# A change to a kernel

A Trainium2 kernel in raw Bass. Each change is traced through the code before it is run; then its result is given, and at the end why.

## The inputs

From the reference program:

~~~python
D_MODEL = 1024
BATCH = 1
SEQ = 512
DEPTH = 2
N_MIXERS = 2
N_POOL_LAYERS = (DEPTH + 1) // 2
N_SSM_LAYERS = DEPTH // 2
RMS_EPS = 1e-5
POOL_WINDOWS = (2, 4, 8, 16)
N_POOL_GROUPS = len(POOL_WINDOWS)
POOL_GROUP = D_MODEL // N_POOL_GROUPS
SSM_EXPAND = 2
D_INNER = SSM_EXPAND * D_MODEL
HEAD_DIM = 64
N_HEADS = D_INNER // HEAD_DIM
N_GROUPS = 4
HEADS_PER_GROUP = N_HEADS // N_GROUPS
D_STATE = 128
CONV_K = 4
CHUNK = 128
CONV_DIM = D_INNER + 2 * N_GROUPS * D_STATE
IN_PROJ_DIM = D_INNER + CONV_DIM + N_HEADS
D_FF = 4 * D_MODEL
kernel_name = "pool_ssd_interleaved_hybrid"
_drawn_inputs = setup_inputs
def setup_inputs(seed: int = 0) -> dict:
    key = jax.random.key(seed)
    ks = jax.random.split(key, 20)
    f32 = jnp.float32
    nrm = lambda k, shape, scale: jax.random.normal(k, shape, f32) * scale
    x = jax.random.normal(ks[0], (BATCH, SEQ, D_MODEL), f32)
    norm_mix_g = 1.0 + nrm(ks[1], (DEPTH, D_MODEL), 0.05)
    norm_mlp_g = 1.0 + nrm(ks[2], (DEPTH, D_MODEL), 0.05)
    pool_w = nrm(ks[3], (N_POOL_LAYERS, N_POOL_GROUPS, POOL_GROUP, POOL_GROUP), POOL_GROUP ** -0.5)
    pool_b = nrm(ks[4], (N_POOL_LAYERS, D_MODEL), 0.02)
    pool_scale = 0.5 + nrm(ks[5], (N_POOL_LAYERS, D_MODEL), 0.05)
    ssm_w_in = nrm(ks[6], (N_SSM_LAYERS, D_MODEL, IN_PROJ_DIM), D_MODEL ** -0.5)
    ssm_conv_w = nrm(ks[7], (N_SSM_LAYERS, CONV_K, CONV_DIM), CONV_K ** -0.5)
    ssm_conv_b = nrm(ks[8], (N_SSM_LAYERS, CONV_DIM), 0.02)
    dt0 = jnp.exp(jax.random.uniform(ks[9], (N_SSM_LAYERS, N_HEADS), f32)
                  * (math.log(0.1) - math.log(0.001)) + math.log(0.001))
    ssm_dt_bias = dt0 + jnp.log(-jnp.expm1(-dt0))
    ssm_a_log = jnp.log(jax.random.uniform(ks[10], (N_SSM_LAYERS, N_HEADS), f32, 1.0, 16.0))
    ssm_d = 1.0 + nrm(ks[11], (N_SSM_LAYERS, N_HEADS), 0.1)
    ssm_norm_g = 1.0 + nrm(ks[12], (N_SSM_LAYERS, D_INNER), 0.05)
    ssm_w_out = nrm(ks[13], (N_SSM_LAYERS, D_INNER, D_MODEL), D_INNER ** -0.5)
    mlp_w1 = nrm(ks[14], (DEPTH, D_MODEL, D_FF), D_MODEL ** -0.5)
    mlp_w2 = nrm(ks[15], (DEPTH, D_FF, D_MODEL), D_FF ** -0.5)
    final_g = 1.0 + nrm(ks[16], (D_MODEL,), 0.05)
    return {"x": x, "norm_mix_g": norm_mix_g, "norm_mlp_g": norm_mlp_g,
            "pool_w": pool_w, "pool_b": pool_b, "pool_scale": pool_scale,
            "ssm_w_in": ssm_w_in, "ssm_conv_w": ssm_conv_w, "ssm_conv_b": ssm_conv_b,
            "ssm_dt_bias": ssm_dt_bias, "ssm_a_log": ssm_a_log, "ssm_d": ssm_d,
            "ssm_norm_g": ssm_norm_g, "ssm_w_out": ssm_w_out,
            "mlp_w1": mlp_w1, "mlp_w2": mlp_w2, "final_g": final_g}
def setup_inputs(seed=0):
    import zlib
    import numpy as np
    out = dict(_drawn_inputs(seed))
    spreads = {}
    factors = {'pool_b': 4.522, 'ssm_conv_b': 3.929}
    for name, (base, spread) in spreads.items():
        noise = np.random.default_rng([zlib.crc32(name.encode()), seed]).standard_normal(out[name].shape)
        drawn = base * np.exp(spread * noise) if base else spread * noise
        out[name] = __import__('jax').numpy.asarray(drawn.astype(out[name].dtype))
    for name, factor in factors.items():
        out[name] = (out[name] * factor).astype(out[name].dtype)
    return out
~~~

## The kernel

This version passes the check below. Parts that the changes do not touch are left out, as marked.

~~~python
from contextlib import ExitStack
import concourse.bass as bass
from concourse import mybir
from concourse.alu_op_type import AluOpType as ALU
F32 = mybir.dt.float32
F32R = mybir.dt.float32r
BF16 = mybir.dt.bfloat16
ACT = mybir.ActivationFunctionType
P = 128
TOK = 512
D_MODEL = 1024
KD = D_MODEL // P
D_FF = 4096
WINDOWS = (2, 4, 8, 16)
REACH = 16
HEADS, HD, GROUPS, CHUNKS, CONV_K = 32, 64, 4, 4, 4
HPG = HEADS // GROUPS
GT = HPG * HD // P
D_INNER = HEADS * HD
CONVS = GT + 2
EPS = 1e-5
N_SOFT = 7
U_POOL = 0
U_MLP0 = 2
BLK = 16
U_SSM = U_MLP0 + 64
U_GROUP = U_SSM + 7
PER_GROUP = GT + CONVS
U_OUT = U_SSM + 1 + 4 * PER_GROUP
U_MLP1 = U_OUT + 16
UNITS = U_MLP1 + 64
A_MLP0 = 2
A_SSM = A_MLP0 + 48
A_OUT = A_SSM + 1 + 4 * PER_GROUP
A_MLP1 = A_OUT + 16
COLS = {}
_at = 0
for _name, _n in (("g0", 8), ("g1", 8), ("g2", 8), ("g3", 8), ("gf", 8), ("pool_b", 8),
                  ("pool_scale", 8), ("conv_w", 96), ("conv_b", 24), ("norm_g", 16), ("skip", 16),
                  ("dt_bias", 32), ("a_log", 32)):
    COLS[_name] = _at
    _at += _n
N_PARAMS = _at
CHUNK_AFTER = {2:0,4:1,6:2,8:3}
CHUNK_AFTER_LAST = {2: 0, 4: 1, 5: 2, 6: 3}
T_GATE, T_SQ, T_NORM = 0, 1, (5, 6)
def tok_after(last):
    return 0
def build(nc, xt, x_tok, pooling, weights, params, consts, out_t):
    ctx = ExitStack()
    with ctx:
        sem = lambda name: ctx.enter_context(nc.semaphore(name))
        at = [nc.sbuf_base + 63 & ~63]
        def sb(name, shape, dtype=F32, offset=None):
            size = 4
            for n in shape[1:]:
                size *= n
            where = at[0] if offset is None else offset
            if offset is None:
                at[0] += size + 31 & ~31
            t = nc.alloc_sbuf_tensor_at(name, shape, dtype, offset=where)
            return t, where
        h, _ = sb("residual", [P, KD, TOK])
        xhi, _ = sb("x_hi", [P, KD, TOK], F32R)
        xhi_f = xhi[:, :, :].bitcast(F32)
        xlo, o_xlo = sb("x_lo", [P, KD, TOK], F32R)
        hg, _ = sb("scaled_residual", [P, KD, TOK], F32, o_xlo)
        act_hi, o_hi = sb("act_hi", [P, BLK, TOK], F32R)
        act_hi_f = act_hi[:, :, :].bitcast(F32)
        act_lo, o_lo = sb("act_lo", [P, BLK, TOK], F32R)
        yx, _ = sb("y_accumulated", [P, BLK, TOK], F32, o_lo)
        zs, _ = sb("z_silu", [P, BLK, TOK], F32, o_hi)
        xact, _ = sb("x_conv", [P, GT, TOK], F32, o_hi + 12 * TOK * 4)
        xn, _ = sb("x_token", [P, CHUNKS, D_MODEL], F32, o_hi)
        junk, _ = sb("x_token_squares", [P, D_MODEL], F32, o_lo)
        pools, _ = sb("pooling_matrices", [P, len(WINDOWS), 2 * (P + REACH)], F32, o_lo + 4 * D_MODEL)
        zeros, _ = sb("zeros", [P, TOK], BF16, o_lo + 4 * D_MODEL + 8 * len(WINDOWS) * (P + REACH))
        raw, _ = sb("w_raw", [P, 2, 1024])
        whi, _ = sb("w_hi", [P, 2, 1024], F32R)
        whi_f = whi[:, :, :].bitcast(F32)
        wlo, _ = sb("w_lo", [P, 2, 1024], F32R)
        prm, _ = sb("params", [P, N_PARAMS])
        cst, _ = sb("constants", [P, 3 * P])
        ones, upper, ident = (cst[:, i * P:(i + 1) * P] for i in range(3))
        r_tok, _ = sb("rstd_token", [P, CHUNKS])
        bias, _ = sb("pool_bias", [P, KD])
        tmp, _ = sb("tmp", [P, 2, TOK])
        sq, o_sq = sb("squares", [P, GT, TOK])
        ssq, _ = sb("square_sum", [P, TOK])
        rstd, _ = sb("rstd", [P, TOK])
        pre, _ = sb("conv_in", [P, CONV_K - 1 + TOK])
        bf, _ = sb("b_feature", [P, TOK])
        cf, _ = sb("c_feature", [P, GROUPS, TOK])
        xdt, _ = sb("x_dt", [P, CHUNKS, TOK])
        bt, _ = sb("b_token", [P, CHUNKS, P])
        cbm, _ = sb("cb_masked", [P, CHUNKS, P])
        dec, _ = sb("x_dt_decayed", [P, 2, TOK])
        mbuf, _ = sb("m", [P, 2, HPG * P])
        e2, _ = sb("decay_in", [P, 2, GT, P])
        state, _ = sb("state", [P, TOK])
        ytmp, _ = sb("y_tmp", [P, TOK])
        rg, _ = sb("group_rstd", [P, TOK])
        hd4 = [P, CHUNKS, HEADS]
        dtx, _ = sb("dt_x", hd4)
        neg_abs, _ = sb("dt_neg_abs", hd4)
        ex, _ = sb("dt_exp", hd4)
        mx, _ = sb("dt_max", hd4)
        rc, _ = sb("dt_rc", hd4)
        ser, _ = sb("dt_series", hd4)
        s2, _ = sb("dt_s2", hd4)
        dt_t, _ = sb("dt_token", hd4)
        adt, _ = sb("a_dt", hd4)
        exp_a, _ = sb("exp_a", [P, HEADS])
        cum, _ = sb("cumulated", [P, 2, CHUNKS * HEADS])
        acs_t = cum[:, 0, :]
        dend, _ = sb("decay_to_end", [P, CHUNKS * HEADS])
        cd, _ = sb("chunk_decay", [P, CHUNKS * HEADS])
        diag = sq[:, GT - 1, :]
        acs_f, _ = sb("a_cs_feature", [HEADS, TOK], F32, o_sq)
        eacs_f, _ = sb("exp_a_cs_feature", [HEADS, TOK], F32, o_sq + TOK * 4)
        assert at[0] <= nc.sbuf_usable_end, (at[0], nc.sbuf_usable_end)
        acs_dram = nc.dram_tensor("acs_scratch", [GROUPS, CHUNKS, HPG, P], F32).ap()
        eacs_dram = nc.dram_tensor("eacs_scratch", [GROUPS, CHUNKS, HPG, P], F32).ap()
        bank = [ctx.enter_context(nc.psum_tensor(f"bank{i}", [P, TOK], F32)) for i in range(8)]
        acc = bank[0:2]
        XT_BANK = (bank[2], bank[4], bank[5], bank[6])
        b_misc, b_yd, b_yo, b_st, b_stat = bank[3], bank[4], bank[5], bank[6], bank[7]
        x_landed = [sem(f"x_landed{m}") for m in range(KD)]
        xtok_landed = [sem(f"x_token_landed{c}") for c in range(CHUNKS)]
        pools_landed = sem("pooling_matrices_landed")
        sum_ready = sem("x_sums_ready")
        tok_mean = sem("x_mean_ready")
        tok_root = sem("x_root_ready")
        xn_ready = sem("x_token_normed")
        zeros_ready = sem("zeros_ready")
        mix_ready = sem("mix_ready")
        bias_ready = sem("pool_bias_ready")
        biased = sem("x_biased")
        biased_pool = sem("x_biased_pool")
        params_landed = sem("params_landed")
        consts_landed = sem("consts_landed")
        raw_landed = [sem("raw_landed0"), sem("raw_landed1")]
        hi_ready = sem("w_hi_ready")
        lo_ready = sem("w_lo_ready")
        wt_used = sem("w_used")
        acc_drained = sem("acc_drained")
        pool_added = sem("pool_added")
        h_done = sem("h_done")
        pooled_hi = sem("pooled_hi_ready")
        pooled_lo = sem("pooled_lo_ready")
        xhi_ready = sem("x_hi_ready")
        xlo_ready = sem("x_lo_ready")
        sq_ready = sem("sq_ready")
        ssq_added = sem("ssq_added")
        stat_ready = sem("stat_ready")
        stat_drained = sem("stat_drained")
        sqrt_done = sem("sqrt_done")
        inverted = sem("token_rstd_ready")
        recip_done = sem("recip_done")
        diag_ready = sem("rstd_diagonal_ready")
        spread_ready = sem("rstd_spread")
        pads_clear = sem("pads_clear")
        chain = sem("dve_chain")
        hid_sq_ready = sem("hidden_square_ready")
        hid_hi_ready = sem("hidden_hi_ready")
        hid_lo_ready = sem("hidden_lo_ready")
        conv_step = sem("conv_step")
        conv_ready = sem("conv_ready")
        silu_done = sem("silu_done")
        skip_ready = sem("skip_ready")
        dtt_ready = sem("dt_transposed")
        dt_na = sem("dt_neg_abs_ready")
        dt_exp = sem("dt_exp_ready")
        adt_ready = sem("adt_ready")
        cum_ready = sem("cum_ready")
        acsf_ready = sem("acs_f_ready")
        dend_in = sem("decay_exponent_ready")
        decays = sem("decays_ready")
        scratch = sem("scratch_written")
        tok_ready = sem("token_major_ready")
        xdt_ready = sem("x_dt_ready")
        cbm_ready = sem("cb_ready")
        bt_ready = sem("b_token_ready")
        dec_ready = sem("dec_ready")
        m_landed = [sem("m_landed0"), sem("m_landed1")]
        e_landed = [sem("e_landed0"), sem("e_landed1")]
        seg_step = sem("segment_step")
        seg_ready = sem("segment_ready")
        exp_done = sem("exp_done")
        m_ready = sem("m_ready")
        yd_ready = sem("y_diag_ready")
        yo_ready = sem("y_off_ready")
        st_ready = sem("state_ready")
        y_step = sem("y_step")
        y_done = sem("y_done")
        h_step = sem("state_step")
        state_ready = sem("state_updated")
        gated = sem("gated")
        yn_ready = sem("y_normed")
        yhi_ready = sem("y_hi_ready")
        ylo_ready = sem("y_lo_ready")
        hg_ready = sem("scaled_ready")
        out_ready = sem("out_ready")
        out_ready_pool = sem("out_ready_pool")
        out_written = sem("out_written")
        def col(name, i, n=1):
            return prm[:, bass.ds(COLS[name] + i, n)]
        prep_from = [None, None, (h_done, 8), (acc_drained, A_OUT + 8), (h_done, 24)]
        gains = ["g0", "g1", "g2", "g3", "gf"]
        sq_base = [None, 0, 8, 32, 40]
        add_base = [None, 1, 10, 31, 40]
        stat_of = [None, 0, 1, 6, 7]
        SSM_SQ, SSM_ADD, SSM_STAT = 16, 18, 2
        block = ctx.enter_context(nc.Block())
        @block.sync
        def _(sp):
            def load_weights(c, r=0):
                if c >= 2:
                    sp.wait_ge(lo_ready, 2 * (c - 1) + 2 * r)
                sp.dma_start(raw[:, c % 2, :], weights[bass.ds(c + r, 1), :, :].rearrange("a p n -> (a p) n")
                             ).then_inc(raw_landed[c % 2], 16)
            def load_acs(g, c):
                sp.dma_start(mbuf[:, c % 2, :],
                             acs_dram[bass.ds(g, 1), c, :, :].rearrange("g h t -> g (h t)")
                             .to_broadcast([P, HPG * P])).then_inc(m_landed[c % 2], 16)
            def load_exp_acs(g, c):
                heads = eacs_dram[bass.ds(g, 1), c, :, :].rearrange("g (i two) t -> g two i t", two=2)
                for half in range(2):
                    sp.dma_start(e2[64 * half:64 * half + 64, c % 2, :, :],
                                 heads[:, half, :, :].to_broadcast([64, GT, P])).then_inc(e_landed[c % 2], 16)
            for c in range(CHUNKS):
                sp.dma_start(xn[:, c, :], x_tok[c, :, :]).then_inc(xtok_landed[c], 16)
            load_weights(0)
            for m in range(KD):
                if m == 2:
                    load_weights(1)
                sp.dma_start(h[:, m, :], xt[m, :, :]).then_inc(x_landed[m], 16)
            sp.dma_start(cst[:, :], consts).then_inc(consts_landed, 16)
            with sp.Fori(0, (U_GROUP - 1) // 2 - 1) as i:
                load_weights(2, 2 * i)
                load_weights(3, 2 * i)
            load_weights(U_GROUP - 1)
            load_weights(U_GROUP)
            sp.wait_ge(acsf_ready, 1)
            sp.wait_ge(decays, 3)
            for g in range(GROUPS):
# ... lines 247 to 295 left out
        def _(act):
            act.dma_start(pools[:, :, :], pooling).then_inc(pools_landed, 16)
            act.dma_start(prm[:, :], params).then_inc(params_landed, 16)
            def round_half(c, half, r=0):
                if isinstance(r, int) and c + r >= UNITS:
                    return
                if half == 0:
                    act.wait_ge(raw_landed[c % 2], 16 * (c // 2 + 1) + 8 * r)
                if c >= 2:
                    act.wait_ge(wt_used, 2 * (c - 2) + half + 1 + 2 * r)
                part = slice(512 * half, 512 * half + 512)
                act.activation(whi[:, c % 2, part], raw[:, c % 2, part], ACT.Copy).then_inc(hi_ready, 1)
            def round_weights(c, r=0):
                round_half(c, 0, r)
                round_half(c, 1, r)
            def square(m, slot):
                act.activation(sq[:, slot, :], h[:, bass.ds(m, 1), :].rearrange("p a t -> p (a t)"),
                               ACT.Square).then_inc(sq_ready, 1)
# ... lines 314 to 326 left out
            def root(k, buf=r_tok):
                act.wait_ge(stat_drained, k + 1)
                act.activation(buf[:, :], buf[:, :], ACT.Sqrt).then_inc(sqrt_done, 1)
# ... lines 330 to 338 left out
            def pooled(m):
                act.wait_ge(mix_ready, m + 1)
                act.activation(xhi[:, m, :], bank[m][:, :], ACT.Copy, scale=col("g0", m)
                               ).then_inc(pooled_hi, 1)
            def add_bias(m):
                act.wait_ge(x_landed[m], 16)
                act.activation(h[:, m, :], h[:, m, :], ACT.Identity, bias=bias[:, m:m + 1]).then_inc(biased, 1)
# ... lines 346 to 378 left out
                    def down(i, r):
                        for e in range(4):
                            round_weights(u0 + 32 * blk + BLK + e + 2, r)
                            if blk == 1 and e % 2:
                                prepare(n_next, 2 * i + e // 2, e // 2, n_next == 4)
# ... lines 384 to 387 left out
            def silu(dst, slot):
                act.activation(dst, tmp[:, slot:slot + 1, :], ACT.Silu).then_inc(silu_done, 1)
            def conv_silu(g, q):
                act.wait_ge(conv_ready, CONVS * g + q + 1)
                dst = (bf[:, :].unsqueeze(1) if q == 0 else cf[:, bass.ds(g, 1), :] if q == 1
                       else xact[:, q - 2:q - 1, :])
                silu(dst, (q + 1) % 2)
                if q >= 2:
                    act.wait_ge(silu_done, PER_GROUP * g + q + 1)
                    act.activation(yx[:, bass.ds(GT * g + q - 2, 1), :], xact[:, q - 2:q - 1, :], ACT.Copy,
                                   scale=col("skip", GT * g + q - 2)).then_inc(skip_ready, 1)
# ... lines 399 to 414 left out
            def exp_segments(g, c):
                act.wait_ge(seg_ready, 4 * g + c + 1)
                act.activation(mbuf[:, c % 2, :], mbuf[:, c % 2, :], ACT.Exp).then_inc(exp_done, 1)
            def group_squares(g):
                act.wait_ge(gated, g + 1)
                for i in range(GT):
                    act.activation(sq[:, i:i + 1, :], yx[:, bass.ds(GT * g + i, 1), :],
                                   ACT.Square).then_inc(sq_ready, 1)
            def group(g, r, first=False, last=False):
                sched = CHUNK_AFTER_LAST if last else CHUNK_AFTER
                for t in range(PER_GROUP + (2 if last else 0)):
# ... lines 426 to 439 left out
                    if t == tok_after(last):
                        act.wait_ge(tok_ready, 6 * g + CHUNKS + 1)
                        act.activation(bt[:, :, :], b_misc[:, :].rearrange("p (c n) -> p c n", c=CHUNKS),
                                       ACT.Copy).then_inc(bt_ready, 1)
                    if not first and t == T_SQ:
                        group_squares(g - 1)
                    if t + 1 in sched:
                        exp_segments(g, sched[t + 1])
                    if not first and t == T_SQ + 2:
                        root(SSM_STAT - 1 + g)
                    if last and t == 9:
# ... lines 451 to 461 left out
        def _(pool):
            pool.memset(pre[:, 0:CONV_K - 1], 0.0).then_inc(pads_clear, 1)
            def split_half(c, half, r=0):
                if isinstance(r, int) and c + r >= UNITS:
                    return
                pool.wait_ge(hi_ready, 2 * c + half + 1 + 2 * r)
                part = slice(512 * half, 512 * half + 512)
                pool.tensor_tensor(wlo[:, c % 2, part], raw[:, c % 2, part], whi_f[:, c % 2, part],
                                   ALU.subtract).then_inc(lo_ready, 1)
            def split_weights(c, r=0):
                split_half(c, 0, r)
                split_half(c, 1, r)
            def clear_sum(n):
                if n > 1:
                    pool.wait_ge(stat_ready, stat_of[n])
                pool.memset(ssq[:, :], 0.0).then_inc(ssq_added, 1)
            def add_squares(n, m, slot):
                pool.wait_ge(sq_ready, sq_base[n] + m + 1)
                pool.wait_ge(ssq_added, add_base[n] + m)
                pool.tensor_tensor(ssq[:, :], ssq[:, :], sq[:, slot, :], ALU.add).then_inc(ssq_added, 1)
# ... lines 482 to 500 left out
                    def down(i, r):
                        for e in range(4):
                            split_weights(u0 + 32 * blk + BLK + e + 2, r)
                            if blk == 1 and e % 2:
                                add_squares(n_next, 2 * i + e // 2, e // 2)
# ... lines 506 to 511 left out
            def decayed(g, c):
                pool.wait_ge(xdt_ready, 4 * g + c + 1)
                if c == 2:
                    pool.wait_ge(st_ready, 3 * g + 1)
                pool.tensor_tensor(
                    dec[:, c % 2, :].rearrange("p (h d) -> p h d", h=HPG),
                    xdt[:, c, :].rearrange("p (h d) -> p h d", h=HPG),
                    dend[:, bass.ds(HEADS * c + HPG * g, HPG)].unsqueeze(2).to_broadcast([P, HPG, HD]),
                    ALU.mult).then_inc(dec_ready, 1)
            def group_sum(g, of=(1, 2, 3)):
                if of[0] == 1:
                    pool.wait_ge(stat_ready, SSM_STAT + g)
                for i in of:
                    pool.wait_ge(sq_ready, SSM_SQ + GT * g + i + 1)
                    if i > 1:
                        pool.wait_ge(ssq_added, SSM_ADD + (GT - 1) * g + i - 1)
                    pool.tensor_tensor(ssq[:, :], sq[:, 0, :] if i == 1 else ssq[:, :], sq[:, i, :],
                                       ALU.add).then_inc(ssq_added, 1)
            def y_residue(g, i):
                pool.wait_ge(yhi_ready, GT * g + i + 1)
                tile = bass.ds(GT * g + i, 1)
                pool.tensor_tensor(act_lo[:, tile, :], yx[:, tile, :], act_hi_f[:, tile, :],
                                   ALU.subtract).then_inc(ylo_ready, 1)
            def group(g, r, first=False, last=False):
                for t in range(PER_GROUP + (2 if last else 0)):
# ... lines 537 to 541 left out
                    if t == 3:
                        decayed(g, 2)
                    if not first and t == T_SQ + 2:
                        group_sum(g - 1, (3,))
                    if not first and t == T_NORM[0] + 1:
                        y_residue(g - 1, 0)
                        y_residue(g - 1, 1)
                    split_half(U_GROUP + 2 + t, 1, r)
                    if not first and t == T_SQ + 1:
                        group_sum(g - 1, (1, 2))
                    if not first and t == T_NORM[1] + 1:
                        y_residue(g - 1, 2)
                        y_residue(g - 1, 3)
# ... lines 555 to 572 left out
        def _(pe):
            def three(out, wh, wl, xh, xl, start, stop):
                pe.matmul(out, wh, xh, start=start, stop=False)
                pe.matmul(out, wh, xl, start=False, stop=False)
                return pe.matmul(out, wl, xh, start=False, stop=stop)
            def unit(c, r, out, hi, lo, tile0, start=True, stop=True, tile_wait=None):
                for k in range(8):
                    if k % 4 == 0:
                        pe.wait_ge(lo_ready, 2 * c + k // 4 + 1 + 2 * r)
                    if tile_wait is not None:
                        tile_wait(k)
                    w = slice(P * k, P * k + P)
                    last = three(out, whi[:, c % 2, w], wlo[:, c % 2, w], hi[:, tile0 + k, :],
                                 lo[:, tile0 + k, :], start and k == 0, stop and k == 7)
                    if k % 4 == 3:
                        last.then_inc(wt_used, 1)
            def accumulator(a, r=0):
                pe.wait_ge(acc_drained, a - 1 + r)
                return acc[a % 2][:, :]
            def statistic(tiles):
                pe.wait_ge(ssq_added, tiles)
                pe.matmul(b_stat[:, :], ones, ssq[:, :], start=True, stop=True).then_inc(stat_ready, 1)
            def statistic_by_token(tiles, others=None):
                pe.wait_ge(ssq_added, tiles)
                for c in range(CHUNKS):
                    last = pe.matmul(b_stat[:, c:c + 1], ssq[:, P * c:P * c + P], ones[:, 0:1],
                                     start=True, stop=True)
                last.then_inc(stat_ready, 1)
            def spread(n):
                pe.wait_ge(diag_ready, CHUNKS * (n + 1))
                pe.matmul(b_stat[:, :], ones, diag[:, :], start=True, stop=True).then_inc(spread_ready, 1)
# ... lines 604 to 617 left out
            def pool_maps(gi):
                pe.wait_ge(lo_ready, gi + 1)
                pe.wait_ge(pooled_lo, 2 * gi + 2)
                for mt in range(2):
                    for k in range(2):
                        w = bass.ds(512 * (gi % 2) + 256 * mt + 128 * k, P)
                        last = three(bank[2 * gi + mt][:, :], whi[:, gi // 2, w], wlo[:, gi // 2, w],
                                     xhi[:, 2 * gi + k, :], xlo[:, 2 * gi + k, :], k == 0, k == 1)
                last.then_inc(wt_used, 1)
# ... lines 627 to 683 left out
            def c_chunk(g, c):
                return cf[:, bass.ds(g, 1), P * c:P * c + P].rearrange("p a t -> p (a t)")
# ... lines 686 to 704 left out
            def group(g, r, first=False, last=False):
                sched = CHUNK_AFTER_LAST if last else CHUNK_AFTER
                for t in range(PER_GROUP + (2 if last else 0)):
# ... lines 708 to 712 left out
                    if t == tok_after(last):
                        token_major(g, first)
                    if not first and t == T_SQ + 2:
                        pe.wait_ge(cbm_ready, g + 1)
                        statistic_by_token(SSM_ADD + (GT - 1) * g)
                    if not first and t == T_SQ + 3:
                        spread(g - 1)
                    if t in sched:
# ... lines 721 to 734 left out
        def _(dve):
            steps = [0]
            def link(ins):
                steps[0] += 1
                ins.then_inc(chain, 1)
                dve.wait_ge(chain, steps[0])
            def residue(n, m):
                dve.wait_ge(xhi_ready, 8 * (n - 1) + m + 1)
                tile = bass.ds(m, 1)
                dve.scalar_tensor_tensor(out=xlo[:, tile, :], in0=h[:, tile, :], scalar=col(gains[n], m),
                                         in1=xhi_f[:, tile, :], op0=ALU.mult, op1=ALU.subtract
                                         ).then_inc(xlo_ready, 1)
            def mean(k, buf, n):
                dve.wait_ge(stat_ready, k + 1)
                dve.tensor_scalar(buf[:, :], b_stat[:, :], 1.0 / n, EPS, ALU.mult, ALU.add
                                  ).then_inc(stat_drained, 1)
            def invert(k, buf, roots):
                if roots is None:
                    dve.wait_ge(stat_drained, k + 1)
                else:
                    dve.wait_ge(sqrt_done, roots)
                dve.reciprocal(buf[:, :], buf[:, :]).then_inc(recip_done, 1)
            def diagonals(k, n, roots):
                dve.wait_ge(stat_ready, k + 1)
                dve.tensor_scalar(r_tok[:, :], b_stat[:, 0:CHUNKS], 1.0 / n, EPS, ALU.mult, ALU.add
                                  ).then_inc(stat_drained, 1)
                dve.wait_ge(sqrt_done, roots)
                dve.reciprocal(r_tok[:, :], r_tok[:, :]).then_inc(inverted, 1)
                dve.wait_ge(inverted, roots - 1)
                for c in range(CHUNKS):
                    dve.tensor_scalar(diag[:, P * c:P * c + P], ident, r_tok[:, c:c + 1], None, ALU.mult
                                      ).then_inc(diag_ready, 1)
# ... lines 767 to 780 left out
            def pooled_residue(m):
                dve.wait_ge(pooled_hi, m + 1)
                dve.scalar_tensor_tensor(out=xlo[:, m, :], in0=bank[m][:, :], scalar=col("g0", m),
                                         in1=xhi_f[:, m, :], op0=ALU.mult, op1=ALU.subtract
                                         ).then_inc(pooled_lo, 1)
            def add_pooled(m):
                dve.wait_ge(wt_used, m // 2 + 1)
                if m < 5:
                    dve.wait_ge(biased, m + 1)
                else:
                    dve.wait_ge(biased_pool, m - 4)
                dve.scalar_tensor_tensor(out=h[:, m, :], in0=bank[m][:, :], scalar=col("pool_scale", m),
                                         in1=h[:, m, :], op0=ALU.mult, op1=ALU.add
                                         ).then_inc(acc_drained if m < 2 else pool_added, 1)
# ... lines 795 to 904 left out
            def by_head(ap):
                return ap.rearrange("p (h d) -> p h d", h=HPG)
            def of_group(t, c, g, n):
                return t[:, bass.ds(HEADS * c + HPG * g, HPG)].unsqueeze(2).to_broadcast([P, HPG, n])
            def y_chunk(g, c):
                return yx[:, bass.ds(GT * g, GT), P * c:P * c + P]
            def tiles(ap):
                return ap.rearrange("p (i t) -> p i t", i=GT)
            def segment(g, c):
                dve.wait_ge(m_landed[c % 2], 16 * (c // 2 + 1) + 32 * g)
                m = by_head(mbuf[:, c % 2, :])
                dve.tensor_tensor(m, m, of_group(acs_t, c, g, P), ALU.subtract).then_inc(seg_step, 1)
                dve.wait_ge(seg_step, 4 * g + c + 1)
                dve.tensor_scalar(m, m, 0.0, None, ALU.min).then_inc(seg_ready, 1)
            def decay_times_cb(g, c):
                dve.wait_ge(exp_done, 4 * g + c + 1)
                dve.wait_ge(cbm_ready, g + 1)
                m = by_head(mbuf[:, c % 2, :])
                dve.tensor_tensor(m, m, cbm[:, c:c + 1, :].to_broadcast([P, HPG, P]), ALU.mult
                                  ).then_inc(m_ready, 1)
# ... lines 925 to 941 left out
            def update_state(g, c):
                dve.wait_ge(st_ready, 3 * g + c + 1)
                if c == 0:
                    dve.tensor_copy(state[:, :], b_st[:, :]).then_inc(state_ready, 1)
                    return
                dve.wait_ge(state_ready, 3 * g + c)
                dve.tensor_tensor(by_head(state[:, :]), by_head(state[:, :]), of_group(cd, c, g, HD), ALU.mult
                                  ).then_inc(h_step, 1)
                dve.wait_ge(h_step, 2 * g + c)
                dve.tensor_tensor(state[:, :], state[:, :], b_st[:, :], ALU.add).then_inc(state_ready, 1)
            def token_major(g):
                for c in range(CHUNKS):
                    dve.wait_ge(tok_ready, 6 * g + c + 1)
                    dve.tensor_tensor(by_head(xdt[:, c, :]), by_head(XT_BANK[c][:, :]),
                                      of_group(dt_t[:, :, :].rearrange("p c h -> p (c h)"), c, g, HD), ALU.mult
                                      ).then_inc(xdt_ready, 1)
                dve.wait_ge(tok_ready, 6 * g + 6)
                dve.tensor_tensor(cbm[:, :, :], b_stat[:, :].rearrange("p (c t) -> p c t", c=CHUNKS),
                                  upper.unsqueeze(1).to_broadcast([P, CHUNKS, P]), ALU.mult).then_inc(cbm_ready, 1)
            def gate(g):
                dve.wait_ge(y_done, 4 * g + 4)
                y = yx[:, bass.ds(GT * g, GT), :]
                dve.tensor_tensor(y, y, zs[:, bass.ds(GT * g, GT), :], ALU.mult).then_inc(gated, 1)
            def take_spread(g):
                dve.wait_ge(spread_ready, g + 1)
                dve.tensor_scalar(rg[:, :], b_stat[:, :], 1.0, None, ALU.mult).then_inc(recip_done, 1)
            def norm_y(g, i):
                dve.wait_ge(recip_done, SSM_STAT + g + 1)
                tile = bass.ds(GT * g + i, 1)
                y = yx[:, tile, :]
                dve.scalar_tensor_tensor(out=y, in0=y, scalar=col("norm_g", GT * g + i),
                                         in1=rg[:, :].unsqueeze(1), op0=ALU.mult, op1=ALU.mult
                                         ).then_inc(yn_ready, 1)
                dve.wait_ge(yn_ready, GT * g + i + 1)
                dve.tensor_scalar(act_hi[:, tile, :], y, 1.0, None, ALU.mult).then_inc(yhi_ready, 1)
            def group(g, r, first=False, last=False):
                sched = CHUNK_AFTER_LAST if last else CHUNK_AFTER
                for t in range(PER_GROUP + (2 if last else 0)):
# ... lines 980 to 991 left out
                    if t == tok_after(last):
                        token_major(g)
                    if not first and t == T_SQ + 2:
                        diagonals(SSM_STAT - 1 + g, D_INNER // GROUPS, 1 + g)
                    if t in sched:
# ... lines 997 to 999 left out
                    if t + 1 in sched:
                        decay_times_cb(g, sched[t + 1])
                    if not first and t == T_SQ + 3:
                        take_spread(g - 1)
                    if not first and t in T_NORM:
                        for i in ((0, 1) if t == T_NORM[0] else (2, 3)):
                            norm_y(g - 1, i)
                    if not first and t == T_GATE:
                        gate(g - 1)
                    if last and t == 7:
# ... lines 1010 to 1015 left out
            def add_output(n):
                a, m = A_OUT + n, n % KD
                dve.wait_ge(wt_used, 2 * (U_OUT + n + 1))
                dve.tensor_tensor(h[:, m, :], h[:, m, :], acc[a % 2][:, :], ALU.add).then_inc(acc_drained, 1)
# ... lines 1020 to 1034 left out
def kernel(**inputs):
# ... lines 1036 to 1039 left out
    def units(w, k_tiles=8):
        k, n = w.shape
        t = w.reshape(k // (P * k_tiles), k_tiles, P, n // P, P)
        return t.transpose(3, 0, 2, 1, 4).reshape(-1, P, k_tiles * P)
    def mlp(i):
        w1, w2 = a["mlp_w1"][i], a["mlp_w2"][i]
        parts = []
        for blk in range(2):
            cols = slice(blk * BLK * P, (blk + 1) * BLK * P)
            parts += [units(w1[:, cols]), units(w2[cols, :])]
        return parts
# ... lines 1051 to 1055 left out
    def conv_cols(g):
        return np.r_[b0 - x0 + g * P:b0 - x0 + (g + 1) * P, c0 - x0 + g * P:c0 - x0 + (g + 1) * P,
                     g * gw:(g + 1) * gw]
# ... lines 1059 to 1067 left out
    def tiles(v):
        return v.reshape(-1, P).T
# ... lines 1070 to 1088 left out
        before = ((l + P - s < w) / w)[:, :REACH]
# ... lines 1090 to 1096 left out
    args = [nc.dram_tensor(k, list(v.shape), F32, kind="ExternalInput").ap() for k, v in arrays.items()]
    out_t = nc.dram_tensor("out_t", [KD, P, TOK], F32, kind="ExternalOutput").ap()
# ... lines 1099 to 1102 left out
~~~

## The check

Each version is built for the chip and then run in the instruction-level simulator with its race detector on. The run must end, and the outputs must be finite and agree with the reference within bounds. A version can fail by a data race, a semaphore race, a deadlock, NaN or inf, wrong values, a read of memory that it has not written, or a refusal by the build. The simulator fills memory that was never written with NaN and refuses most reads of bytes that still belong to an earlier tile.

## Change 1, to the kernel above

~~~diff
--- before.py
+++ after.py
@@ -43,7 +43,7 @@
 N_PARAMS = _at
 CHUNK_AFTER = {2:0,4:1,6:2,8:3}
 CHUNK_AFTER_LAST = {2: 0, 4: 1, 5: 2, 6: 3}
-T_GATE, T_SQ, T_NORM = 0, 1, (5, 6)
+T_GATE, T_SQ, T_NORM = 0, 0, (4, 5)
 def tok_after(last):
     return 0
 def build(nc, xt, x_tok, pooling, weights, params, consts, out_t):
~~~

### Trace

1. The single hunk changes `T_GATE, T_SQ, T_NORM = 0, 1, (5, 6)` to `0, 0, (4, 5)`. For each group with `not first`, one step earlier: ACT `group_squares` 1→0, Pool `group_sum` 2→1 and 3→2, PE `statistic_by_token` 3→2, `spread` 4→3, DVE `diagonals` 3→2, `take_spread` 4→3, ACT `root` 3→2, DVE `norm_y` 5,6→4,5, Pool `y_residue` 6,7→5,6. Touched are `sq`/`diag`, `ssq`, `b_stat` (bank 7), `r_tok`, `rg`, `yx`, `act_hi`, `act_lo`. `gate` stays at 0. No size or semaphore constant changes.

2. Can ACT now block at t=0? It issues `bt` after `act.wait_ge(tok_ready, 6 * g + CHUNKS + 1)`, then `act.wait_ge(gated, g)`. DVE raises `gated` at the end of its t=0, after `token_major(g)`. For g=1 that needs `tok_ready` 12 and `y_done` 4. `bt` is issued before the block, and `exp_segments` is not due at t=0, since 1 is in neither schedule. The printed DVE code at t=0 therefore needs nothing ACT issues after the squares. No cycle shows; parts of `group` and PE `token_major` are left out.

3. Is `sq` free at t=0? For g=1, slots 0 and 1 held `acs_f` and `eacs_f`. Their scratch feeds the `mbuf` and `e2` loads used to form y for group 0, and `gate(0)` waits `y_done` 4. The same wait guarded the old position; the scratch waits are left out. For g=2, Pool's reads of slots 0..3 precede `stat_ready` through `ssq_added`. The read of slot 3 as `diag` precedes `spread_ready`, which DVE waits on in `take_spread(0)` before a later `gate(1)`. `gated` carries that to ACT.

4. Does Pool meet its counts? For g=1, `group_sum(0, (1, 2))` at t=1 waits `stat_ready` 2, then `sq_ready` 16+2 and 16+3, with `ssq_added` 19 before the second add. At t=2 the last add waits `sq_ready` 20 and `ssq_added` 20, giving 21. PE waits `SSM_ADD + 3 * 1` = 21. For g=3 PE waits 27, after nine adds. The squares were issued at ACT t=0, before every Pool wait.

5. Pool's order with `decayed(g, 2)` changes: at t=3 it used to precede the last add, and now the add comes a step earlier. The add depends on ACT t=0 and earlier Pool adds, not on chunk 0, so it cannot wait on `decayed`. `decayed(g, 2)` waits `st_ready` 3g+1 from chunk 0, placed at PE t=2 after the statistic, which needs only that earlier add and `cbm_ready`. No loop.

6. Is bank 7 safe at t=2? The CB product is drained by DVE's `token_major` at t=0, and PE still has `pe.wait_ge(cbm_ready, g + 1)` before the statistic. DVE reads four columns after `stat_ready`; `spread` waits `diag_ready` 4g, produced after that read. `take_spread` waits `spread_ready` g. The next group's CB write comes later than before relative to this read. Closed.

7. Could PE, DVE and ACT lock at t=2, now that a chunk shares the step? DVE runs `diagonals` ahead of `if t in sched`; PE runs `statistic_by_token` ahead of its chunk. `mean` data goes PE → DVE `stat_drained` → ACT `root` → DVE `inverted` → `diag_ready`. ACT has no `exp_segments` at t=2, because 3 is not scheduled. For the chunk, `m_ready` comes from DVE's `decay_times_cb(g, 0)` at t=1. PE's `spread` at t=3 needs only the diagonals already issued at DVE t=2.

8. At t=3 DVE has `decay_times_cb(g, 1)` before `take_spread`. It needs ACT's exponential at t=3, whose root was passed at t=2. That does not need the spread result. The last schedule also has 2 and 4, so the same order holds.

9. Are the normalisation buffers ready at t=4? `norm_y(0, i)` waits `recip_done` 3, the increment of `take_spread(0)` at t=3. ACT's reads of `yx` precede the whole statistic chain. `act_hi` tiles 0..3 replace `zs` tiles already used by `gate(0)`. For g=3 the tiles are 8..11, clear of `xact` at 12..15. Pool's t=5 residues wait `yhi_ready` 1 and 2 from DVE t=4; the t=6 residues wait 3 and 4 from t=5. At last-group t=5 DVE also has chunk 2, with PE needing `decayed` from Pool t=3, already past. Closed.

10. `root` counts stay ordered: g=1 uses `stat_drained` 3 and `sqrt_done` 2; g=3 uses 5 and 4. The sequence of increments on each engine is unchanged, so no wait gains a new supplier.

11. No fault is found. The riskiest new access is ACT's write of `sq` at t=0, closed by `act.wait_ge(gated, g + 1)`. What remains is dependence on left-out lines of `group`. The forecast is a pass.

Verdict before the run: it passes the check (chance of passing: 87 in 100).

### Result

The version passed the check.

## Why change 1 passed

A near version read memory that it had not written, or went out of bounds:

~~~text
RuntimeError: Attempt to read data for sbuf tensor act_lo_54 (id: 11) accessed memory that's potentially conflicting with
  - y_accumulated_55 (line 61, 
~~~

From that version to this one:

~~~diff
--- before.py
+++ after.py
@@ -44,5 +44,5 @@
 CHUNK_AFTER = {2:0,4:1,6:2,8:3}
 CHUNK_AFTER_LAST = {2: 0, 4: 1, 5: 2, 6: 3}
-T_GATE, T_SQ, T_NORM = 0, 1, (4, 9)
+T_GATE, T_SQ, T_NORM = 0, 0, (4, 5)
 def tok_after(last):
     return 0
~~~

Of the two moved numbers, `T_NORM` is the one shown to break. Pool's `group` runs `y_residue(g - 1, 2)` and `y_residue(g - 1, 3)` only under `t == T_NORM[1] + 1`, inside `for t in range(PER_GROUP + (2 if last else 0))`. With `GT` 4 and `CONVS` 6, `PER_GROUP` is 10, so t ends at 9, or at 11 in the last group. Now the test is `t == 6`, inside every group.

In the near version `T_NORM` was `(4, 9)`, so the test was `t == 10`. Only the last group reaches it, so tiles 2 and 3 of the first two groups never got a residue. `yx` is placed at `o_lo`, the bytes of `act_lo`, so those tiles still held `y_accumulated`. The message names both tensors; the reader is likely a matmul of the output units, whose lines are left out. The rule that decides it comes from the code's loop bound, and the refusal of bytes belonging to another tensor from the message.

The earlier squares hold by `act.wait_ge(gated, g + 1)` before ACT writes `sq`, and each earlier norm by `recip_done`. Pool's in-place write of `act_lo` over `yx` waits for `yhi_ready`, raised after DVE read the tile.

On a chip. No chip run of this version is shown, and a pass in the simulator leaves that open.

The trace in hindsight. The forecast was right. Step 9 came nearest the deciding place: it put the residues at t=5 and t=6 with `yhi_ready` 1 to 4, which recounts correctly, but did not compare those trips with `PER_GROUP` 10. Step 11 ranked the `sq` write as the riskiest; the near failure concerned `T_NORM`.

Step 10 is false in "The sequence of increments on each engine is unchanged". On Pool the last `ssq_added` of `group_sum` now comes before the `dec_ready` of `decayed(g, 2)`, as step 5 itself says; only the order within each semaphore is kept.

Steps 2, 3 and 11 rest partly on left-out lines of `group`, `token_major` and the loads. The pass settles their doubts for the simulator.

To carry over. When a constant chooses the trip of an unrolled loop in which work is done, check that every trip derived from it, such as `T_NORM[1] + 1`, lies below the shortest loop's bound; work guarded by a trip never reached is silently dropped.
